# A change to a kernel

A Trainium2 kernel in Tile for eight cores. Each change is traced through the code before it is run; then its result is given, and at the end why.

## The inputs

From the reference program:

~~~python
D_MODEL = 1024
BATCH = 1
SEQ = 1024
DEPTH = 2
LRU_WIDTH = D_MODEL
LRU_BLOCKS = 8
LRU_BLOCK = LRU_WIDTH // LRU_BLOCKS
CONV_WIDTH = 4
LRU_C = 8.0
HEAD_DIM = 64
N_Q_HEADS = D_MODEL // HEAD_DIM
N_KV_HEADS = 2
GQA_GROUP = N_Q_HEADS // N_KV_HEADS
ATTN_WIDTH = N_Q_HEADS * HEAD_DIM
KV_WIDTH = N_KV_HEADS * HEAD_DIM
WINDOW = 128
REL_BUCKETS = 32
REL_MAX_DIST = 128
CHUNK = 128
GMLP_WIDTH = 2 * D_MODEL
GMLP_GROUPS = 8
GMLP_GROUP_DIM = GMLP_WIDTH // GMLP_GROUPS
EPS = 1e-6
N_EVEN = (DEPTH + 1) // 2
N_ODD = DEPTH // 2
IN_A_SPLITS = (LRU_WIDTH, LRU_WIDTH, ATTN_WIDTH, KV_WIDTH, KV_WIDTH, ATTN_WIDTH)
IN_A_WIDTH = sum(IN_A_SPLITS)
OUT_A_WIDTH = LRU_WIDTH + ATTN_WIDTH
IN_C_WIDTH = 3 * GMLP_WIDTH
kernel_name = "hybrid_rglru_swa_sink_chunked_gmlp"
~~~

The reference program's inputs, by name, type and shape, before any split over the cores:

~~~text
x: bfloat16 [1, 1024, 1024]
norm_a: bfloat16 [1, 1024]
w_in_a: bfloat16 [1, 1024, 4352]
conv_w: bfloat16 [1, 4, 1024]
conv_b: bfloat16 [1, 1024]
gate_a_w: bfloat16 [1, 8, 128, 128]
gate_a_b: bfloat16 [1, 1024]
gate_x_w: bfloat16 [1, 8, 128, 128]
gate_x_b: bfloat16 [1, 1024]
lru_lambda: bfloat16 [1, 1024]
q_norm_g: bfloat16 [1, 64]
k_norm_g: bfloat16 [1, 64]
sinks: bfloat16 [1, 16]
w_out_a: bfloat16 [1, 2048, 1024]
rel_bias: bfloat16 [32, 16]
norm_c: bfloat16 [1, 1024]
w_in_c: bfloat16 [1, 1024, 6144]
ln_v_g: bfloat16 [1, 2048]
ln_v_b: bfloat16 [1, 2048]
spatial_w: bfloat16 [1, 8, 128, 128]
spatial_b: bfloat16 [1, 8, 128]
w_out_c: bfloat16 [1, 2048, 1024]
~~~

## The kernel

This version passes the check below.

~~~python
import math
import numpy as np
import ml_dtypes
from concourse import mybir
import concourse.bass as bass
from concourse.replica_groups import get_cc_xor_peer_info
BF = mybir.dt.bfloat16
F32 = mybir.dt.float32
ALU = mybir.AluOpType
ACT = mybir.ActivationFunctionType
AX = mybir.AxisListType
EPS = 1e-6
GROUPS = [list(range(8))]
EIGHT = ("core_a", "core_b", "hbm")
def input_shard_spec():
    return {
        "conv_w": (None, None, EIGHT),
        "conv_b": (None, EIGHT),
        "gate_a_w": (None, EIGHT, None, None),
        "gate_a_b": (None, EIGHT),
        "gate_x_w": (None, EIGHT, None, None),
        "gate_x_b": (None, EIGHT),
        "lru_lambda": (None, EIGHT),
        "ln_v_g": (None, "hbm"),
        "ln_v_b": (None, "hbm"),
        "spatial_w": (None, "hbm", None, None),
        "spatial_b": (None, "hbm", None),
    }
def _tables():
    ident = np.eye(128, dtype=np.float32)
    anti = ident[::-1]
    causal = np.triu(np.ones((128, 128), np.float32))
    consts = np.concatenate([ident, anti, causal], 1)
    w = np.arange(384)
    dist = w - 127
    ok = (dist >= 0) & (dist < 128)
    d = np.where(ok, dist, 0)
    df = np.maximum(d, 1).astype(np.float32)
    large = 16 + (np.log(df / np.float32(16)) / np.float32(math.log(8.0)) * 16).astype(np.int32)
    bucket = np.where(d < 16, d, np.minimum(large, 31))
    hot = np.zeros((33, 384), np.float32)
    hot[bucket[ok], w[ok]] = 1.0
    hot[32, ~ok] = 1.0
    first = np.zeros((8, 1), np.float32)
    first[0] = -1e9
    return consts.astype(ml_dtypes.bfloat16), hot.astype(ml_dtypes.bfloat16), first
def kernel(tc, ins, outs):
    nc = tc.nc
    out = outs[0]
    ins = {k: v[:] for k, v in ins.items()}
    consts_np, hot_np, first_np = _tables()
    consts_d = nc.inline_tensor(consts_np, name="tab_consts")
    hot_d = nc.inline_tensor(hot_np, name="tab_hot")
    first_d = nc.inline_tensor(first_np, name="tab_first")
    V, S, T, P = nc.vector, nc.scalar, nc.tensor, nc.gpsimd
    with tc.sbuf_pool(name="per", bufs=1) as per:
        def st(shape, dt, name):
            return per.tile(shape, dt, name=name)
        stream = []
        DATA = mybir.DependencyInfo(mybir.DependencyClass.Sync, mybir.DependencyReason.DATA)
        def load(dst, src, after=None):
            i = nc.sync.dma_start(out=dst, in_=src)
            if len(stream) >= 4:
                tc.add_manual_dep(i.ins, stream[-4].ins.name, DATA, reason="throttle")
            if after is not None:
                tc.add_manual_dep(i.ins, after.ins.name, DATA, reason="behind the gather")
            stream.append(i)
        E = mybir.EngineType
        man = tc.manual_schedule(engines={E.PE, E.DVE, E.Activation, E.Pool, E.SP})
        man.__enter__()
        x_own = st([128, 1024], BF, "x_own")
        xr = ins["x"][0]
        for arm in tc.SwitchCoreId([E.SP], n=128):
            row = arm.logical % 8 * 128
            nc.sync.dma_start(out=x_own[:], in_=xr[row:row + 128, :])
        woa = [per.tile([128, 2, 1024], BF, name=f"woa{i}", tag=f"woa{i}") for i in range(8)]
        def wslot(name, i):
            return per.tile([128, 8, 512], BF, name=name, tag=f"wic{i}")
        wts = st([128, 4, 128], BF, "wts")
        bst = st([128, 4], F32, "bst")
        ncg = st([128, 8], F32, "ncg")
        ident = st([128, 384], BF, "ident")
        recvL = st([128, 8, 128], BF, "recvL")
        recvA = st([128, 8, 128], BF, "recvA")
        I128 = ident[:, 0:128]
        J128 = ident[:, 128:256]
        causT = ident[:, 256:384]
        S.dma_start(out=ident[:], in_=consts_d[:])
        zero = st([128, 512], BF, "zero")
        V.memset(zero[:], 0.0)
        ready = st([128, 1], F32, "ready")
        S.activation(ready[:], zero[:, 0:1], ACT.Square)
        pool_a_cm = tc.sbuf_pool(name="pa", bufs=1)
        pa = pool_a_cm.__enter__()
        ps_cm = tc.psum_pool(name="psa", bufs=1)
        ps = ps_cm.__enter__()
        def at(shape, dt, name, bufs=1, tag=None):
            return pa.tile(shape, dt, name=name, bufs=bufs, tag=tag or name)
        def bank(dt=F32):
            return ps.tile([128, 512 if dt == F32 else 1024], dt, name="s", tag="s", bufs=4)
        def wide():
            return ps.tile([128, 1024], F32, name="w", tag="w", bufs=2)
        hT = [at([128, 2, 8, 128], BF, f"hT{q}") for q in range(4)]
        kvx = at([128, 640], BF, "kvx")
        recvG = at([128, 8, 128], BF, "recvG")
        coll = tc.collective(replica_groups=GROUPS, shared_outs=[*(t[:] for t in hT), recvL[:], recvG[:], kvx[:]], sems=7, stream="a")
        cc = coll.__enter__()
        w_in = ins["w_in_a"][0].rearrange("(k p) n -> p k n", p=128)
        wkv = at([128, 8, 256], BF, "wkv")
        for q in range(2):
            load(wkv[:, q * 4:q * 4 + 4, :], w_in[:, q * 4:q * 4 + 4, 3072:3328])
        pid = nc.sync.partition_id()
        par = pid % 2
        pm = at([128, 1], F32, "pm")
        wq = [wslot("wq0", 8), wslot("wq1", 0)]
        wa = at([128, 3, 8, 128], BF, "wa")
        def load_q(n, parts):
            for q in parts:
                load(wq[n][:, 2 * q:2 * q + 2], w_in[:, 2 * q:2 * q + 2, 2048 + n * 512:2560 + n * 512])
        def load_a(i, off, after=None):
            load(wa[:, i], w_in[:, :, bass.ds(pid * 128 + off, 128)], after)
        load_q(0, [0, 1, 2, 3])
        prm = at([128, 24], BF, "prm")
        load_a(0, 0)
        for i, nm in enumerate(["conv_b", "gate_a_b", "gate_x_b", "lru_lambda"]):
            nc.sync.dma_start(out=prm[:, 20 + i:21 + i], in_=ins[nm].rearrange("o p -> p o"))
        S.dma_start(out=prm[:, 0:8], in_=ins["norm_a"][0].rearrange("(k p) -> p k", p=128))
        relb = at([33, 16], BF, "relb")
        hot = at([33, 384], BF, "hot")
        V.memset(relb[32:33, :], -1e9)
        S.dma_start(out=relb[0:32, :], in_=ins["rel_bias"])
        S.dma_start(out=hot[:], in_=hot_d[:])
        gw = at([128, 256], BF, "gw")
        gqk = at([128, 2, 64], BF, "gqk")
        P.dma_start(out=gqk[:, 0], in_=ins["q_norm_g"].broadcast_to([128, 64]))
        P.dma_start(out=gqk[:, 1], in_=ins["k_norm_g"].broadcast_to([128, 64]))
        prf = at([128, 8], F32, "prf")
        epst = st([128, 3], F32, "epst")
        V.memset(epst[:, 2:3], -0.5)
        six = st([128, 1], F32, "six")
        V.memset(six[:], 1.0 / 16)
        V.memset(epst[:, 0:1], EPS)
        V.memset(epst[:, 1:2], 64 * EPS)
        V.tensor_scalar(prf[:], prm[:, 0:8], 32.0, None, ALU.mult)
        warm = wide()
        for i in range(11):
            T.matmul(warm[:, 0:512], lhsT=zero[:, 0:128], rhs=zero[:], start=True, stop=True)
        def norm_stats(x, both):
            sq = at([128, 1024], BF, "sq", 1, "t2k")
            ssx = at([128, 2], F32, "ssx", 2)
            rsx = at([128, 1], F32, "rsx", 2)
            S.activation(sq[:, 0:512], x[:, 0:512], ACT.Square, accum_out=ssx[:, 0:1])
            if both:
                V.scalar_tensor_tensor(sq[:, 512:1024], x[:, 512:1024], 1.0, x[:, 512:1024], ALU.mult, ALU.mult, accum_out=ssx[:, 1:2])
            else:
                S.activation(sq[:, 512:1024], x[:, 512:1024], ACT.Square, accum_out=ssx[:, 1:2])
            return ssx, rsx
        def norm_pow(ssx, rsx):
            V.scalar_tensor_tensor(rsx[:], ssx[:, 0:1], 1024 * EPS, ssx[:, 1:2], ALU.add, ALU.add)
            P.tensor_tensor(rsx[:], rsx[:], epst[:, 2:3], ALU.pow)
        def norm_diag(rsx):
            rsl = at([128, 1], F32, "rsl", 2)
            dgx = at([128, 2, 128], BF, "dgx", 2)
            rhi = at([128, 1], BF, "rhi", 2)
            V.tensor_copy(rhi[:], rsx[:])
            V.tensor_scalar(dgx[:, 0, :], I128, rsx[:], None, ALU.mult)
            V.tensor_tensor(rsl[:], rsx[:], rhi[:], ALU.subtract)
            V.tensor_scalar(dgx[:, 1, :], I128, rsl[:], None, ALU.mult)
            return dgx
        def norm_mm(x, dgx, pt, q, n):
            for k in range(n):
                kk = q * n + k
                for c in range(2):
                    T.matmul(pt[:, k, :], lhsT=x[:, kk * 128:(kk + 1) * 128], rhs=dgx[:, c, :], start=(k == 0 and c == 0), stop=(k == n - 1 and c == 1))
        def norm_lo(hi, lo, pts):
            for kk in range(8):
                V.scalar_tensor_tensor(lo[:, kk, :], pts[kk], prf[:, kk:kk + 1], hi[:, kk, :], ALU.mult, ALU.subtract)
        prl = at([128, 16], F32, "prl")
        s2 = at([128, 1], F32, "s2")
        ns2 = at([128, 1], F32, "ns2")
        l1 = at([128, 1], F32, "l1")
        l2 = at([128, 1], F32, "l2")
        hba = at([128, 2], F32, "hba")
        gf = at([128, 64], F32, "gf")
        nsnk = at([128, 16], F32, "nsnk")
        snkf = at([128, 16], F32, "snkf")
        dg = at([128, 4, 128], BF, "dg")
        def derive_1():
            V.tensor_copy(prl[:, 12:16], prm[:, 20:24])
            lam = prl[:, 15:16]
            V.tensor_scalar(l1[:], lam, -1.0, None, ALU.mult)
            V.tensor_tensor(l2[:], l1[:], lam, ALU.min)
            V.tensor_scalar(hba[:], prl[:, 13:15], 0.5, None, ALU.mult)
        def derive_act():
            S.activation(l2[:], l2[:], ACT.Exp)
            S.activation(l2[:], l2[:], ACT.Ln, bias=1.0)
        def derive_2():
            V.tensor_copy(prl[:, 8:12], prm[:, 16:20])
            for k in range(4):
                V.tensor_scalar(dg[:, k, :], I128, prl[:, 8 + k:9 + k], None, ALU.mult)
        def derive_3():
            V.scalar_tensor_tensor(s2[:], l1[:], 0.0, l2[:], ALU.max, ALU.add)
            V.tensor_scalar(ns2[:], s2[:], -8.0, None, ALU.mult)
            V.tensor_scalar(s2[:], s2[:], -4.0, None, ALU.mult)
            V.tensor_copy(prl[:, 0:8], prm[:, 8:16])
            V.tensor_scalar(nsnk[:], snk[:], -1.0, None, ALU.mult)
            V.tensor_copy(snkf[:], snk[:])
            V.tensor_copy(ncg[:], prl[:, 0:8])
        hi_o = at([128, 8, 128], BF, "hi_o")
        lo_o = at([128, 8, 128], BF, "lo_o")
        vt = at([128, 2, 2, 72], BF, "vt")
        V.memset(vt[:, :, :, 64:65], 2.0)
        zaT = at([128, 3 + 1024], BF, "zaT")
        V.memset(zaT[:, 0:3], 0.0)
        so = norm_stats(x_own, True)
        norm_pow(*so)
        dgo = norm_diag(so[1])
        pto = [bank()[:, 0:256].rearrange("p (k t) -> p k t", k=2) for _ in range(4)]
        for q in range(4):
            norm_mm(x_own, dgo, pto[q], q, 2)
            ks = slice(2 * q, 2 * q + 2)
            last_hi = V.tensor_tensor(hi_o[:, ks, :], pto[q], prf[:, ks].unsqueeze(2).broadcast_to([128, 2, 128]), ALU.mult)
            sl = hT[q][:]
            inc = cc.remote_dma_broadcast_einops(sl, hi_o[:, ks, :], remote_sem=cc.sems[q], repeat="R p k t -> S p k R t")
            cc.wait_inc(cc.sems[q], inc, acquire=[sl])
        def queries_mm(pq, n, h, c):
            for k in range(8):
                T.matmul(pq, lhsT=h[:, k, :], rhs=wq[n][:, k, :], start=(k == 0 and c == 0), stop=(k == 7 and c == 1))
        pq0 = wide()[:, 0:512]
        queries_mm(pq0, 0, hi_o, 0)
        pf = wide()
        T.matmul(pf[0:16, 0:384], lhsT=relb[:], rhs=hot[:], start=True, stop=True)
        fb = at([16, 384], BF, "fb")
        fd = nc.dram_tensor("bias_rows", [16, 384], BF)
        norm_lo(hi_o, lo_o, [pto[kk // 2][:, kk % 2] for kk in range(8)])
        V.tensor_copy(fb[:], pf[0:16, 0:384])
        load_a(1, 1024, last_hi)
        nc.sync.dma_start(out=gw[:, 0:128], in_=ins["gate_a_w"][0, 0])
        nc.sync.dma_start(out=gw[:, 128:256], in_=ins["gate_x_w"][0, 0])
        nc.sync.dma_start(out=prm[:, 16:20], in_=ins["conv_w"][0].rearrange("w p -> p w"))
        P.dma_start(out=fd[:], in_=fb[:])
        snk = at([128, 16], BF, "snk")
        P.dma_start(out=snk[:], in_=ins["sinks"][0:1, :].broadcast_to([128, 16]))
        P.dma_start(out=prm[:, 8:16], in_=ins["norm_c"][0].rearrange("(k p) -> p k", p=128))
        bsb = at([128, 4], BF, "bsb")
        wsn = at([128, 4, 128], BF, "wsn")
        nc.sync.dma_start(out=pm[:], in_=first_d[bass.ds(pid, 1), :].broadcast_to([128, 1]))
        bias = at([128, 16, 256], BF, "bias")
        fap = fd[:]
        for q in range(4):
            load(bias[:, 4 * q:4 * q + 4], bass.AP(fap.tensor, q * 4 * 384, [[1, 128], [384, 4], [1, 256]]))
        load_q(1, [0, 1, 2, 3])
        load_a(2, 3328)
        def bias_mask(q):
            V.tensor_scalar(bias[:, 4 * q:4 * q + 4, 128:256], bias[:, 4 * q:4 * q + 4, 128:256], pm[:], None, ALU.add)
        w_oa = ins["w_out_a"][0].rearrange("(k p) n -> p k n", p=128)
        w_ic = ins["w_in_c"][0].rearrange("(k p) n -> p k n", p=128)
        w_oc = ins["w_out_c"][0].rearrange("(k p) n -> p k n", p=128)
        for i in range(8):
            for q in range(2):
                load(woa[i][:, q], w_oa[:, 2 * i + q])
        wic = {}
        def load_c(nm, slot, base, c):
            t = wslot(f"wc_{nm}{c}", slot)
            wic[nm, c] = t
            for q in range(4):
                load(t[:, 2 * q:2 * q + 2], w_ic[:, 2 * q:2 * q + 2, bass.ds(par * 1024 + base + c * 512, 512)])
        kT = at([128, 2, 2, 256], BF, "kT")
        def norm_sq(src, heads):
            w = heads * 64
            sqk = at([128, 512], F32, "sqk", 1, "t2k") if heads == 8 else at([128, 128], F32, "sqk2")
            S.activation(sqk[:, 0:w], src, ACT.Square)
            return sqk
        def norm_red(sqk, heads):
            w = heads * 64
            ss = at([128, 8], F32, "ss", 2)
            V.tensor_reduce(ss[:, 0:heads], sqk[:, 0:w].rearrange("p (a b) -> p a b", a=heads), AX.X, ALU.add)
            V.tensor_scalar(ss[:, 0:heads], ss[:, 0:heads], 64 * EPS, None, ALU.add)
            P.tensor_tensor(ss[:, 0:heads], ss[:, 0:heads], epst[:, 2:3].broadcast_to([128, heads]), ALU.pow)
            return ss[:, 0:heads].unsqueeze(2).broadcast_to([128, heads, 64])
        def inv_norm(src, heads):
            return norm_red(norm_sq(src, heads), heads)
        def keys_hi(hi):
            pk = bank()
            for k in range(8):
                T.matmul(pk[:, 0:256], lhsT=hi[:, k, :], rhs=wkv[:, k, :], start=(k == 0), stop=False)
            return pk
        def keys_lo(pk, lo):
            for k in range(8):
                T.matmul(pk[:, 0:128], lhsT=lo[:, k, :], rhs=wkv[:, k, 0:128], start=False, stop=(k == 7))
        def keys_norm(pk, slot):
            rs = inv_norm(pk[:, 0:128], 2)
            k32 = at([128, 2, 64], F32, "k32", 2)
            kg = at([128, 2, 64], F32, "kg", 2)
            kvs = at([128, 640], BF, "kvs")
            khl = kvs[:, 0:512].rearrange("p (g c a d) -> p g c a d", g=2, c=2, a=2)
            S.copy(kvs[:, 512:640], pk[:, 128:256])
            V.tensor_tensor(kg[:], pk[:, 0:128].rearrange("p (g d) -> p g d", g=2), gf[:].unsqueeze(1).broadcast_to([128, 2, 64]), ALU.mult)
            V.tensor_tensor(k32[:], kg[:], rs, ALU.mult)
            V.tensor_copy(khl[:, :, 0, :, :], k32[:].unsqueeze(2).broadcast_to([128, 2, 2, 64]))
            V.tensor_tensor(khl[:, :, 1, :, :], k32[:].unsqueeze(2).broadcast_to([128, 2, 2, 64]), khl[:, :, 0, :, :], ALU.subtract)
            return kvs, khl
        def keys_t(khl, slot):
            pt = bank()
            for g in range(2):
                for c in range(2):
                    T.matmul(pt[:, (g * 2 + c) * 128:(g * 2 + c + 1) * 128], lhsT=khl[:, g, c].rearrange("p a b -> p (a b)"), rhs=J128, start=True, stop=True)
            V.tensor_copy(kT[:, :, :, slot * 128:(slot + 1) * 128], pt[:].rearrange("p (g c t) -> p g c t", g=2, c=2))
        def values_t(own, prev):
            pv = bank()
            for c, v in enumerate((own, prev)):
                T.matmul(pv[:, c * 128:(c + 1) * 128], lhsT=J128, rhs=v, start=True, stop=True)
            V.tensor_copy(vt[:, :, :, 0:64], pv[:, 0:256].rearrange("p (c g d) -> p c g d", c=2, g=2))
        qT = [at([128, 8, 128], BF, f"qT{n}") for n in range(2)]
        def queries_scale(pq, rs):
            q32 = at([128, 8, 64], F32, "q32", 1)
            V.tensor_tensor(q32[:], pq.rearrange("p (h d) -> p h d", h=8), rs, ALU.mult)
            return q32
        def queries_split(q32):
            qhl = at([128, 8, 2, 64], BF, "qhl", 1)
            V.tensor_copy(qhl[:, :, 0, :], q32[:])
            V.tensor_tensor(qhl[:, :, 1, :], q32[:], qhl[:, :, 0, :], ALU.subtract)
            return qhl
        def queries_t(n, qhl):
            pt = bank(BF)
            for h in range(8):
                T.transpose(pt[:, h * 128:(h + 1) * 128], qhl[:, h].rearrange("p a b -> p (a b)"), I128)
            V.tensor_copy(qT[n][:].rearrange("p h t -> p (h t)"), pt[:])
        def scores(g):
            sc = wide()
            sv = sc[:].rearrange("p (h j) -> p h j", h=4)
            kg = g // 2
            for b in range(2):
                for h in range(2):
                    hd = 4 * g + 2 * b + h
                    for c in range(2):
                        T.matmul(sv[:, 2 * b + h, :], lhsT=qT[hd // 8][:, hd % 8, :], rhs=kT[:, kg, c, :], start=(h == 0 and c == 0), stop=(h == 1 and c == 1))
            return sv
        def softmax_dve(g, sv):
            mx = at([128, 4], F32, "mx", 2)
            es = at([128, 4], F32, "es", 2)
            pe = at([128, 4, 256], BF, "pe", 2)
            hs = slice(4 * g, 4 * g + 4)
            sb = at([128, 4, 256], F32, "sb0", 1, "wkv") if g % 2 == 0 else per.tile([128, 4, 256], F32, name="sb1", tag="wic7")
            for h in range(4):
                V.tensor_tensor_reduce(sb[:, h, :], sv[:, h, :], bias[:, 4 * g + h, :], 1.0, snkf[:, 4 * g + h:4 * g + h + 1], ALU.add, ALU.max, mx[:, h:h + 1])
            V.tensor_scalar(mx[:], mx[:], -1.0, None, ALU.mult)
            P.tensor_tensor(es[:], mx[:], snkf[:, hs], ALU.add)
            return mx, es, pe, sb
        def softmax_act(t):
            mx, es, pe, sb = t
            for h in range(4):
                S.activation(pe[:, h, :], sb[:, h, :], ACT.Exp, bias=mx[:, h:h + 1])
            S.activation(es[:], es[:], ACT.Exp)
            return pe, es
        def softmax(g, sv):
            return softmax_act(softmax_dve(g, sv))
        def probs_t(g, pe, on_act=False):
            pp = bank(BF)
            for h in range(4):
                for c in range(2):
                    T.transpose(pp[:, (h * 2 + c) * 128:(h * 2 + c + 1) * 128], pe[:, h, c * 128:(c + 1) * 128], I128)
            pT = at([128, 4, 2, 128], BF, "pT", 2)
            (S.copy if on_act else V.tensor_copy)(pT[:].rearrange("p h c q -> p (h c q)"), pp[:])
            return pT
        def values(g, pT, es):
            kg = g // 2
            po = bank()
            for h in range(4):
                for c in range(2):
                    T.matmul(po[:, h * 72:h * 72 + 65], lhsT=pT[:, h, c, :], rhs=vt[:, c, kg, 0:65], start=(c == 0), stop=(c == 1))
            pov = po[:, 0:288].rearrange("p (h d) -> p h d", h=4)
            rd = at([128, 4], F32, "rd", 2)
            V.scalar_tensor_tensor(rd[:], es[:], 2.0, pov[:, :, 64], ALU.mult, ALU.add)
            V.reciprocal(rd[:], rd[:])
            V.tensor_tensor(yb[:, g * 256:(g + 1) * 256].rearrange("p (h d) -> p h d", h=4), pov[:, :, 0:64], rd[:].unsqueeze(2).broadcast_to([128, 4, 64]), ALU.mult)
        xa = at([128, 1024], BF, "xa")
        sg = at([128, 1024], BF, "sg")
        ti = at([128, 1024], F32, "ti")
        aa = at([128, 1024], F32, "aa")
        a2 = at([128, 1024], F32, "a2")
        hbuf = a2
        def zmat(m, hh):
            return zpart(bank(), m, hh, range(8))
        def zpart(p, m, hh, ks):
            for k in ks:
                T.matmul(p[:], lhsT=wa[:, m, k, :], rhs=hT[k // 2][:, k % 2, hh * 4:hh * 4 + 4, :], start=(k == 0), stop=(k == 7))
            return p
        def gate_t(p):
            tg = at([128, 512], F32, "tg", 1)
            S.activation(tg[:], p[:], ACT.Tanh, scale=0.5)
            return tg
        def gate_m(p, tg, hh, dst):
            V.scalar_tensor_tensor(dst[:, hh * 512:(hh + 1) * 512], tg[:], 1.0, p[:], ALU.add, ALU.mult)
        def gate(p, hh, dst):
            gate_m(p, gate_t(p), hh, dst)
        def lru_in(hh):
            sl = slice(hh * 512, (hh + 1) * 512)
            pxa = bank()
            for k in range(4):
                T.matmul(pxa[:], lhsT=dg[:, k, :], rhs=zaT[:, hh * 512 + k:hh * 512 + k + 512], start=(k == 0), stop=(k == 3))
            S.activation(xa[:, sl], pxa[:], ACT.Identity, bias=prl[:, 12:13])
        def lru_gates(hh):
            sl = slice(hh * 512, (hh + 1) * 512)
            pri = wide()
            pr = pri[:, 0:512]
            pi = pri[:, 512:1024]
            T.matmul(pr, lhsT=gw[:, 0:128], rhs=xa[:, sl], start=True, stop=True)
            T.matmul(pi, lhsT=gw[:, 128:256], rhs=xa[:, sl], start=True, stop=True)
            tr = aa[:, sl]
            S.activation(tr, pr, ACT.Tanh, bias=hba[:, 0:1], scale=0.5)
            S.activation(ti[:, sl], pi, ACT.Tanh, bias=hba[:, 1:2], scale=0.5)
            S.activation(a2[:, sl], tr, ACT.Exp, bias=ns2[:], scale=ns2[:])
            V.scalar_tensor_tensor(ti[:, sl], ti[:, sl], 1.0, xa[:, sl], ALU.add, ALU.mult)
        def lru_decay(hh):
            tr = aa[:, hh * 512:(hh + 1) * 512]
            S.activation(tr, tr, ACT.Exp, bias=s2[:], scale=s2[:])
        def a2a(dst, src, i):
            inc = cc.remote_dma_broadcast_einops(dst, src, remote_sem=cc.sems[i], rearrange="R p S f -> S p R f")
            cc.wait_inc(cc.sems[i], inc, acquire=[dst])
        yb = at([128, 1024], BF, "yb")
        sgb = at([128, 8, 128], BF, "sgb")
        yT = at([128, 8, 128], BF, "yT")
        yf = yT[:].rearrange("p a b -> p (a b)")
        sgbf = sgb[:].rearrange("p a b -> p (a b)")
        pk1 = keys_hi(hi_o)
        keys_lo(pk1, lo_o)
        V.scalar_tensor_tensor(gf[:], gqk[:, 0], 8.0, gqk[:, 1], ALU.mult, ALU.mult)
        kvs, kh1 = keys_norm(pk1, 1)
        for arm in tc.SwitchCoreId([E.Pool], n=128):
            r = arm.logical % 8
            nxt = (r + 1) % 8
            peer = get_cc_xor_peer_info(arm.logical, r ^ nxt, node_id_4=arm.node_id_4)
            mask = 0
            for bit in [i for i in range(16) if peer.peer_dma_mask >> i & 1][:8]:
                mask |= 1 << bit
            cc.remote_dma(kvx[:], kvs[:], remote_sem=cc.sems[6], pid=peer.peer_pid, routing_id=peer.peer_routing_id, dma_engine_mask=mask)
        cc.wait_inc(cc.sems[6], 8, acquire=[kvx[:]])
        queries_mm(pq0, 0, lo_o, 1)
        sq0 = norm_sq(pq0, 8)
        rs0 = norm_red(sq0, 8)
        derive_1()
        derive_act()
        derive_2()
        pza = wide()
        for q in range(4):
            for hh in range(2):
                for k in (2 * q, 2 * q + 1):
                    T.matmul(pza[:, hh * 512:(hh + 1) * 512], lhsT=wa[:, 0, k, :], rhs=hT[q][:, k % 2, hh * 4:hh * 4 + 4, :], start=(k == 0), stop=(k == 7))
        for hh in range(2):
            S.copy(zaT[:, 3 + hh * 512:515 + hh * 512], pza[:, hh * 512:(hh + 1) * 512])
        q0 = queries_scale(pq0, rs0)
        qh0 = queries_split(q0)
        derive_3()
        kh0 = kvx[:, 0:512].rearrange("p (g c a d) -> p g c a d", g=2, c=2, a=2)
        P.dma_start(out=wsn[:], in_=ins["spatial_w"][0].rearrange("g t s -> t g s"))
        P.dma_start(out=bsb[:], in_=ins["spatial_b"][0].rearrange("g t -> t g"))
        def lru_mul(hh):
            sl = slice(hh * 512, (hh + 1) * 512)
            P.tensor_tensor(ti[:, sl], a2[:, sl], ti[:, sl], ALU.mult)
        def lru_scan(hh):
            sl = slice(hh * 512, (hh + 1) * 512)
            V.tensor_tensor_scan(hbuf[:, sl], aa[:, sl], ti[:, sl], 0.0 if hh == 0 else hbuf[:, 511:512], ALU.mult, ALU.add)
        def lru_out(hh):
            sl = slice(hh * 512, (hh + 1) * 512)
            P.tensor_tensor(yf[:, sl], hbuf[:, sl], sg[:, sl], ALU.mult)
        sc = {}
        sm = {}
        pT = {}
        pg0 = zmat(1, 0)
        lru_in(0)
        lru_in(1)
        queries_t(0, qh0)
        keys_t(kh1, 0)
        keys_t(kh0, 1)
        values_t(kvs[:, 512:640], kvx[:, 512:640])
        for q in range(4):
            bias_mask(q)
        gate(pg0, 0, sg)
        lru_gates(0)
        lru_decay(0)
        pg1 = zmat(1, 1)
        tg1 = gate_t(pg1)
        sc[0] = scores(0)
        s0 = softmax_dve(0, sc[0])
        lru_gates(1)
        S.activation(a2[:], a2[:], ACT.Sqrt, bias=six[:], scale=-1.0 / 16)
        gate_m(pg1, tg1, 1, sg)
        lru_mul(0)
        pq1 = bank()[:]
        queries_mm(pq1, 1, hi_o, 0)
        queries_mm(pq1, 1, lo_o, 1)
        sq1_ = norm_sq(pq1, 8)
        rs1 = norm_red(sq1_, 8)
        lru_mul(1)
        lru_decay(1)
        sm[0] = softmax_act(s0)
        sc[1] = scores(1)
        s1 = softmax_dve(1, sc[1])
        sm[1] = softmax_act(s1)
        pb0 = zmat(2, 0)
        tb0 = gate_t(pb0)
        lru_scan(0)
        lru_out(0)
        q1 = queries_scale(pq1, rs1)
        qh1 = queries_split(q1)
        pb1 = zpart(bank(), 2, 1, range(4))
        pT[0] = probs_t(0, sm[0][0], True)
        lru_scan(1)
        lru_out(1)
        a2a(recvL[:], yT[:], 4)
        queries_t(1, qh1)
        gate_m(pb0, tb0, 0, sgbf)
        zpart(pb1, 2, 1, range(4, 8))
        tb1 = gate_t(pb1)
        values(0, pT[0], sm[0][1])
        sc[2] = scores(2)
        gate_m(pb1, tb1, 1, sgbf)
        pT[1] = probs_t(1, sm[1][0], True)
        sm[2] = softmax(2, sc[2])
        a2a(recvG[:], sgb[:], 5)
        coll.__exit__(None, None, None)
        hx = [st([128, 4, 128], BF, f"hx{n}") for n in range(2)]
        rx2 = st([128, 13], F32, "rx2")
        rx3 = st([128, 12], F32, "rx3")
        yx = [st([128, 4, 128], BF, f"yx{n}") for n in range(2)]
        gat = [st([128, 8, 256], BF, f"gat{n}") for n in range(4)]
        shared = [t[:] for t in (*hx, rx2, rx3, *yx, *gat)]
        oc_cm = tc.collective(replica_groups=GROUPS, shared_outs=shared, sems=10, stream="out")
        oc = oc_cm.__enter__()
        def swap(dst, src, sem):
            for arm in tc.SwitchCoreId([E.Pool], n=128):
                peer = get_cc_xor_peer_info(arm.logical, 1, node_id_4=arm.node_id_4)
                oc.remote_dma(dst, src, remote_sem=oc.sems[sem], pid=peer.peer_pid, routing_id=peer.peer_routing_id, dma_engine_mask=peer.peer_dma_mask)
            oc.wait_inc(oc.sems[sem], 16, acquire=[dst])
        sc[3] = scores(3)
        values(1, pT[1], sm[1][1])
        sm[3] = softmax(3, sc[3])
        pw = bank(BF)
        for g in range(4):
            T.transpose(pw[:, g * 128:(g + 1) * 128], wsn[:, g, :], I128)
        V.tensor_tensor(wts[:], pw[:, 0:512].rearrange("p (g t) -> p g t", g=4), causT.unsqueeze(1).broadcast_to([128, 4, 128]), ALU.mult)
        pacc = [bank()[:], wide()[:, 0:512]]
        def out_a(src, ks, n):
            for k in ks:
                T.matmul(pacc[n], lhsT=src[:, k % 8, :], rhs=woa[k // 2][:, k % 2, n * 512:(n + 1) * 512], start=(k == 0), stop=(k == 15))
        out_a(recvL, range(0, 4), 0)
        pT[2] = probs_t(2, sm[2][0])
        out_a(recvL, range(4, 8), 0)
        values(2, pT[2], sm[2][1])
        pT[3] = probs_t(3, sm[3][0])
        out_a(recvL, range(0, 4), 1)
        def att_t(n):
            py = bank(BF)
            for k in range(4):
                T.transpose(py[:, k * 128:(k + 1) * 128], yb[:, (n * 4 + k) * 128:(n * 4 + k + 1) * 128], I128)
            V.tensor_tensor(recvA[:, n * 4:n * 4 + 4, :], py[:, 0:512].rearrange("p (k t) -> p k t", k=4), recvG[:, n * 4:n * 4 + 4, :], ALU.mult)
        att_t(0)
        values(3, pT[3], sm[3][1])
        out_a(recvL, range(4, 6), 1)
        out_a(recvA, range(8, 12), 0)
        att_t(1)
        out_a(recvL, range(6, 8), 1)
        V.tensor_copy(bst[:], bsb[:])
        load_c("v", 4, 2048, 0)
        load_c("v", 5, 2048, 1)
        load_c("g", 6, 4096, 0)
        load_c("u", 0, 0, 0)
        load_c("g", 8, 4096, 1)
        load_c("u", 7, 0, 1)
        pool_a_cm.__exit__(None, None, None)
        with tc.sbuf_pool(name="pc", bufs=1, reuse_waits="tile") as pc:
            def ct(shape, dt, name, bufs=1):
                return pc.tile(shape, dt, name=name, bufs=bufs)
            woc = [[ct([128, 8, 256], BF, f"woc{i}_{h}") for h in range(2)] for i in range(4)]
            lng = ct([128, 1024], BF, "lng")
            lnb = ct([128, 1024], BF, "lnb")
            P.dma_start(out=lng[:], in_=ins["ln_v_g"].broadcast_to([128, 1024]))
            P.dma_start(out=lnb[:], in_=ins["ln_v_b"].broadcast_to([128, 1024]))
            for h in range(2):
                first_k = (par if h == 0 else (pid + 1) % 2) * 8
                for i in range(4):
                    for q in range(2):
                        load(woc[i][h][:, 4 * q:4 * q + 4], w_oc[:, bass.ds(first_k + 4 * q, 4), i * 256:(i + 1) * 256])
            x1 = ct([128, 1024], F32, "x1")
            x1b = ct([128, 1024], BF, "x1b")
            sq1 = ct([128, 512], BF, "sq1")
            ss1 = ct([128, 2], F32, "ss1")
            hc = [ct([128, 4, 128], BF, f"hc{n}") for n in range(2)]
            def residual_b(n):
                sl = slice(n * 512, (n + 1) * 512)
                V.tensor_tensor(x1b[:, sl], pacc[n], x_own[:, sl], ALU.add)
            def residual_f(n):
                sl = slice(n * 512, (n + 1) * 512)
                V.tensor_tensor(x1[:, sl], pacc[n], x_own[:, sl], ALU.add)
                S.activation(sq1[:], x1[:, sl], ACT.Square, accum_out=ss1[:, n:n + 1])
            def norm_c_t(n):
                ptx = bank(BF)
                for k in range(4):
                    T.transpose(ptx[:, k * 128:(k + 1) * 128], x1b[:, (n * 4 + k) * 128:(n * 4 + k + 1) * 128], I128)
                V.tensor_tensor(hc[n][:], ptx[:, 0:512].rearrange("p (k t) -> p k t", k=4), ncg[:, 4 * n:4 * n + 4].unsqueeze(2).broadcast_to([128, 4, 128]), ALU.mult)
                swap(hx[n][:], hc[n][:], n)
            def zmm(p, h, nm, c, ks):
                for k in ks:
                    T.matmul(p, lhsT=h[k // 4][:, k % 4, :], rhs=wic[nm, c][:, k, :], start=(k == 0), stop=(k == 7))
            out_a(recvA, range(12, 16), 0)
            residual_b(0)
            out_a(recvA, range(8, 12), 1)
            norm_c_t(0)
            out_a(recvA, range(12, 16), 1)
            residual_b(1)
            pvo = [bank(), bank()]
            for c in range(2):
                zmm(pvo[c][:], hc, "v", c, range(0, 4))
                if c == 0:
                    norm_c_t(1)
            residual_f(0)
            residual_f(1)
            m2 = ct([128, 13], F32, "m2")
            m3 = ct([128, 12], F32, "m3")
            rvb = ct([128, 2], F32, "rvb")
            V.tensor_tensor(m2[:, 12:13], ss1[:, 0:1], ss1[:, 1:2], ALU.add)
            V.tensor_scalar(m2[:, 12:13], m2[:, 12:13], 1.0 / 1024, EPS, ALU.mult, ALU.add)
            V.tensor_copy(rvb[:, 0:1], m2[:, 12:13])
            for c in range(2):
                zmm(pvo[c][:], hc, "v", c, range(4, 8))
                V.bn_stats(m2[:, 6 * c:6 * c + 6], pvo[c][:])
            swap(rx2[:], m2[:], 2)
            pvx = [bank(), bank()]
            for c in range(2):
                zmm(pvx[c][:], hx, "v", c, range(8))
                V.bn_stats(m3[:, 6 * c:6 * c + 6], pvx[c][:])
            swap(rx3[:], m3[:], 3)
            hr = ct([128, 2], F32, "hr")
            hr2 = ct([128, 2], F32, "hr2")
            vn = [[ct([128, 512], BF, f"vn{r}{c}") for c in range(2)] for r in range(2)]
            def spatial_stats(r, mine, theirs):
                ag = ct([128, 24], F32, f"ag{r}")
                mv = ct([128, 2], F32, f"mv{r}")
                c1 = ct([128, 1], F32, f"c1{r}")
                c0 = ct([128, 1], F32, f"c0{r}")
                V.tensor_copy(ag[:, 0:12], mine[:, 0:12])
                V.tensor_copy(ag[:, 12:24], theirs[:, 0:12])
                V.bn_aggr(mv[:], ag[:])
                V.scalar_tensor_tensor(c1[:], rvb[:, r:r + 1], EPS, mv[:, 1:2], ALU.mult, ALU.add)
                P.tensor_tensor(c1[:], c1[:], epst[:, 2:3], ALU.pow)
                V.scalar_tensor_tensor(c0[:], mv[:, 0:1], -1.0, c1[:], ALU.mult, ALU.mult)
                return c0, c1
            def spatial_norm(r, st_, pv, engs):
                c0, c1 = st_
                for c in range(2):
                    S.activation(vn[r][c][:], pv[c][:], ACT.Identity, bias=c0[:], scale=c1[:])
                for c in range(2):
                    sl = slice(c * 512, (c + 1) * 512)
                    engs[c].tensor_tensor(vn[r][c][:], vn[r][c][:], lng[:, sl], ALU.mult)
                    engs[c].tensor_tensor(vn[r][c][:], vn[r][c][:], lnb[:, sl], ALU.add)
            V.tensor_copy(rvb[:, 1:2], rx2[:, 12:13])
            spatial_norm(1, spatial_stats(1, m3, rx2), pvx, (V, V))
            P.tensor_tensor(hr[:], rvb[:], epst[:, 2:3].broadcast_to([128, 2]), ALU.pow)
            V.scalar_tensor_tensor(hr2[:], hr[:], 0.5, hr[:], ALU.mult, ALU.mult)
            V.tensor_scalar(hr[:], hr[:], 0.5, None, ALU.mult)
            own_stats = spatial_stats(0, m2, rx3)
            yT2 = [[ct([128, 4, 128], BF, f"yT{r}{c}") for c in range(2)] for r in range(2)]
            yc = [[ct([128, 512], BF, f"yc{r}{c}") for c in range(2)] for r in range(2)]
            def spatial(r, c):
                psg = bank()[:]
                for g in range(2):
                    T.matmul(psg[:, g * 256:(g + 1) * 256], lhsT=wts[:, 2 * c + g, :], rhs=vn[r][c][:, g * 256:(g + 1) * 256], start=True, stop=True)
                return psg
            def gate_c(r, c, tgc, pg):
                V.scalar_tensor_tensor(tgc[:], tgc[:], 1.0, pg, ALU.add, ALU.mult)
            def gate_s(c, psg, tgc, bc):
                for g in range(2):
                    gs = slice(g * 256, (g + 1) * 256)
                    V.scalar_tensor_tensor(bc[:, gs], psg[:, gs], bst[:, 2 * c + g:2 * c + g + 1], tgc[:, gs], ALU.add, ALU.mult)
            def gated(r, c, mid=None):
                tgc = ct([128, 512], F32, "tgc", 2)
                bc = ct([128, 512], F32, "bc", 2)
                wgu = wide()
                pg, pu = wgu[:, 0:512], wgu[:, 512:1024]
                if r:
                    zmm(pg, hx, "g", c, range(8))
                    zmm(pu, hx, "u", c, range(8))
                    S.activation(tgc[:], pg, ACT.Tanh, scale=hr[:, r:r + 1])
                    if mid:
                        mid()
                    psg = spatial(r, c)
                    gate_c(r, c, tgc, pg)
                    gate_s(c, psg, tgc, bc)
                else:
                    pg = bank()[:]
                    zmm(pg, hc, "g", c, range(8))
                    S.activation(tgc[:], pg, ACT.Tanh, scale=hr[:, r:r + 1])
                    gate_c(r, c, tgc, pg)
                    zmm(pu, hc, "u", c, range(4))
                    mid()
                    psg = spatial(r, c)
                    gate_s(c, psg, tgc, bc)
                    zmm(pu, hc, "u", c, range(4, 8))
                V.scalar_tensor_tensor(yc[r][c][:], pu, hr2[:, r:r + 1], bc[:], ALU.mult, ALU.mult)
            def yc_t(r, c):
                pt = bank(BF)
                for k in range(4):
                    T.transpose(pt[:, k * 128:(k + 1) * 128], yc[r][c][:, k * 128:(k + 1) * 128], I128)
                S.copy(yT2[r][c][:], pt[:, 0:512].rearrange("p (k t) -> p k t", k=4))
                if r:
                    swap(yx[c][:], yT2[r][c][:], 4 + c)
            gated(1, 0)
            spatial_norm(0, own_stats, pvo, (V, P))
            gated(1, 1, lambda: yc_t(1, 0))
            gated(0, 0, lambda: yc_t(1, 1))
            gated(0, 1, lambda: yc_t(0, 0))
            ob = ct([128, 1024], BF, "ob")
            ov = out[0].rearrange("(r p) n -> p r n", p=128)
            pieces = [(i * 256, i * 256 + 256) for i in range(4)]
            acc = [wide(), bank(), bank(), wide()]
            def out_c(n, ys, half, ks):
                for k in ks:
                    T.matmul(acc[n][:, 0:256], lhsT=ys[k // 4][:, k % 4, :], rhs=woc[n][half][:, k, :], start=(half == 0 and k == 0), stop=(half == 0 and k == 7))
            for n in range(2):
                out_c(n, yT2[0], 0, range(4))
                out_c(n, yx, 1, range(8))
                if n == 0:
                    yc_t(0, 1)
            for n, (a, b) in enumerate(pieces):
                if n >= 2:
                    out_c(n, yT2[0], 0, range(4))
                    out_c(n, yx, 1, range(8))
                out_c(n, yT2[0], 0, range(4, 8))
                V.tensor_tensor(ob[:, a:b], acc[n][:, 0:256], x1[:, a:b], ALU.add)
            for arm in tc.SwitchCoreId([E.Pool, E.SP], n=128):
                rank = arm.logical % 8
                if rank:
                    peer = get_cc_xor_peer_info(arm.logical, rank, node_id_4=arm.node_id_4)
                    for n, (a, b) in enumerate(pieces):
                        oc.remote_dma(gat[n][:, rank, :], ob[:, a:b], remote_sem=oc.sems[6 + n], pid=peer.peer_pid, routing_id=peer.peer_routing_id, dma_engine_mask=peer.peer_dma_mask)
                else:
                    total = sum(bin(get_cc_xor_peer_info(arm.logical + r, r, node_id_4=arm.node_id_4).peer_dma_mask).count("1") for r in range(1, 8))
                    for n, (a, b) in enumerate(pieces):
                        oc.wait_inc(oc.sems[6 + n], total, acquire=[gat[n][:]])
                        nc.sync.dma_start(out=ov[:, 0, a:b], in_=ob[:, a:b])
                        nc.sync.dma_start(out=ov[:, 1:8, a:b], in_=gat[n][:, 1:8, :])
            oc_cm.__exit__(None, None, None)
        man.__exit__(None, None, None)
        ps_cm.__exit__(None, None, None)
~~~

## The check

Each version is built for the chip and then run in the instruction-level simulator with its race detector on. The run must end, and the outputs must be finite and agree with the reference within bounds. A version can fail by a data race, a semaphore race, a deadlock, NaN or inf, wrong values, a read of memory that it has not written, or a refusal by the build. The simulator fills memory that was never written with NaN and refuses most reads of bytes that still belong to an earlier tile. Tile gives a tile its slot at its first write; tiles of one tag take their slots in the order in which the code first writes them, while other ready work may be reordered; a deadlock over slots is found when the kernel is built. The race detector takes semaphore waits and drains, with what follows from them, as order. Queue order serves between TensorE's matmuls and transposes, except in the row-tile case below; on another engine it does not order a compute instruction's write after an earlier compute instruction's read, whatever the distance. It also counts as data races, when nothing orders them, two engines on one PSUM bank and 32-partition quadrant, reads included; two matmuls from different row tiles of one tiling mode into one bank and quadrant; and two Pool instructions in which different Q7 cores both read or both write the same 16 partitions, the cores being counted from each operand's start partition. A wait on an engine's compute instruction covers its earlier compute instructions. Most reads of SBUF or PSUM bytes last written under another tensor's name are refused, padding included.

## Change 1, to the kernel above

~~~diff
--- before.py
+++ after.py
@@ -6,6 +6,7 @@
 from concourse.replica_groups import get_cc_xor_peer_info
 BF = mybir.dt.bfloat16
 F32 = mybir.dt.float32
+F16 = mybir.dt.float16
 ALU = mybir.AluOpType
 ACT = mybir.ActivationFunctionType
 AX = mybir.AxisListType
@@ -100,8 +101,8 @@
             return ps.tile([128, 512 if dt == F32 else 1024], dt, name="s", tag="s", bufs=4)
         def wide():
             return ps.tile([128, 1024], F32, name="w", tag="w", bufs=2)
-        hT = [at([128, 2, 8, 128], BF, f"hT{q}") for q in range(4)]
-        kvx = at([128, 640], BF, "kvx")
+        hT = [at([128, 2, 8, 128], F16, f"hT{q}") for q in range(4)]
+        kvx = at([128, 384], F16, "kvx")
         recvG = at([128, 8, 128], BF, "recvG")
         coll = tc.collective(replica_groups=GROUPS, shared_outs=[*(t[:] for t in hT), recvL[:], recvG[:], kvx[:]], sems=7, stream="a")
         cc = coll.__enter__()
@@ -159,22 +160,13 @@
             V.scalar_tensor_tensor(rsx[:], ssx[:, 0:1], 1024 * EPS, ssx[:, 1:2], ALU.add, ALU.add)
             P.tensor_tensor(rsx[:], rsx[:], epst[:, 2:3], ALU.pow)
         def norm_diag(rsx):
-            rsl = at([128, 1], F32, "rsl", 2)
-            dgx = at([128, 2, 128], BF, "dgx", 2)
-            rhi = at([128, 1], BF, "rhi", 2)
-            V.tensor_copy(rhi[:], rsx[:])
-            V.tensor_scalar(dgx[:, 0, :], I128, rsx[:], None, ALU.mult)
-            V.tensor_tensor(rsl[:], rsx[:], rhi[:], ALU.subtract)
-            V.tensor_scalar(dgx[:, 1, :], I128, rsl[:], None, ALU.mult)
+            dgx = at([128, 128], BF, "dgx")
+            V.tensor_scalar(dgx[:], I128, rsx[:], None, ALU.mult)
             return dgx
         def norm_mm(x, dgx, pt, q, n):
             for k in range(n):
                 kk = q * n + k
-                for c in range(2):
-                    T.matmul(pt[:, k, :], lhsT=x[:, kk * 128:(kk + 1) * 128], rhs=dgx[:, c, :], start=(k == 0 and c == 0), stop=(k == n - 1 and c == 1))
-        def norm_lo(hi, lo, pts):
-            for kk in range(8):
-                V.scalar_tensor_tensor(lo[:, kk, :], pts[kk], prf[:, kk:kk + 1], hi[:, kk, :], ALU.mult, ALU.subtract)
+                T.matmul(pt[:, k, :], lhsT=x[:, kk * 128:(kk + 1) * 128], rhs=dgx[:], start=(k == 0), stop=(k == n - 1))
         prl = at([128, 16], F32, "prl")
         s2 = at([128, 1], F32, "s2")
         ns2 = at([128, 1], F32, "ns2")
@@ -206,9 +198,8 @@
             V.tensor_scalar(nsnk[:], snk[:], -1.0, None, ALU.mult)
             V.tensor_copy(snkf[:], snk[:])
             V.tensor_copy(ncg[:], prl[:, 0:8])
-        hi_o = at([128, 8, 128], BF, "hi_o")
-        lo_o = at([128, 8, 128], BF, "lo_o")
-        vt = at([128, 2, 2, 72], BF, "vt")
+        hi_o = at([128, 8, 128], F16, "hi_o")
+        vt = at([128, 2, 2, 72], F16, "vt")
         V.memset(vt[:, :, :, 64:65], 2.0)
         zaT = at([128, 3 + 1024], BF, "zaT")
         V.memset(zaT[:, 0:3], 0.0)
@@ -223,16 +214,17 @@
             sl = hT[q][:]
             inc = cc.remote_dma_broadcast_einops(sl, hi_o[:, ks, :], remote_sem=cc.sems[q], repeat="R p k t -> S p k R t")
             cc.wait_inc(cc.sems[q], inc, acquire=[sl])
-        def queries_mm(pq, n, h, c):
+        def queries_mm(pq, n):
             for k in range(8):
-                T.matmul(pq, lhsT=h[:, k, :], rhs=wq[n][:, k, :], start=(k == 0 and c == 0), stop=(k == 7 and c == 1))
+                T.matmul(pq, lhsT=hi_o[:, k, :], rhs=wq[n][:, k, :], start=(k == 0), stop=(k == 7))
         pq0 = wide()[:, 0:512]
-        queries_mm(pq0, 0, hi_o, 0)
+        queries_mm(pq0, 0)
         pf = wide()
         T.matmul(pf[0:16, 0:384], lhsT=relb[:], rhs=hot[:], start=True, stop=True)
         fb = at([16, 384], BF, "fb")
         fd = nc.dram_tensor("bias_rows", [16, 384], BF)
-        norm_lo(hi_o, lo_o, [pto[kk // 2][:, kk % 2] for kk in range(8)])
+        i16 = at([128, 128], F16, "i16")
+        V.tensor_copy(i16[:], I128)
         V.tensor_copy(fb[:], pf[0:16, 0:384])
         load_a(1, 1024, last_hi)
         nc.sync.dma_start(out=gw[:, 0:128], in_=ins["gate_a_w"][0, 0])
@@ -265,7 +257,7 @@
             wic[nm, c] = t
             for q in range(4):
                 load(t[:, 2 * q:2 * q + 2], w_ic[:, 2 * q:2 * q + 2, bass.ds(par * 1024 + base + c * 512, 512)])
-        kT = at([128, 2, 2, 256], BF, "kT")
+        kT = at([128, 2, 256], F16, "kT")
         def norm_sq(src, heads):
             w = heads * 64
             sqk = at([128, 512], F32, "sqk", 1, "t2k") if heads == 8 else at([128, 128], F32, "sqk2")
@@ -275,7 +267,7 @@
             w = heads * 64
             ss = at([128, 8], F32, "ss", 2)
             V.tensor_reduce(ss[:, 0:heads], sqk[:, 0:w].rearrange("p (a b) -> p a b", a=heads), AX.X, ALU.add)
-            V.tensor_scalar(ss[:, 0:heads], ss[:, 0:heads], 64 * EPS, None, ALU.add)
+            V.tensor_scalar(ss[:, 0:heads], ss[:, 0:heads], 64 * EPS, 2.0 ** -20, ALU.add, ALU.mult)
             P.tensor_tensor(ss[:, 0:heads], ss[:, 0:heads], epst[:, 2:3].broadcast_to([128, heads]), ALU.pow)
             return ss[:, 0:heads].unsqueeze(2).broadcast_to([128, heads, 64])
         def inv_norm(src, heads):
@@ -283,49 +275,37 @@
         def keys_hi(hi):
             pk = bank()
             for k in range(8):
-                T.matmul(pk[:, 0:256], lhsT=hi[:, k, :], rhs=wkv[:, k, :], start=(k == 0), stop=False)
+                T.matmul(pk[:, 0:256], lhsT=hi[:, k, :], rhs=wkv[:, k, :], start=(k == 0), stop=(k == 7))
             return pk
-        def keys_lo(pk, lo):
-            for k in range(8):
-                T.matmul(pk[:, 0:128], lhsT=lo[:, k, :], rhs=wkv[:, k, 0:128], start=False, stop=(k == 7))
         def keys_norm(pk, slot):
             rs = inv_norm(pk[:, 0:128], 2)
-            k32 = at([128, 2, 64], F32, "k32", 2)
-            kg = at([128, 2, 64], F32, "kg", 2)
-            kvs = at([128, 640], BF, "kvs")
-            khl = kvs[:, 0:512].rearrange("p (g c a d) -> p g c a d", g=2, c=2, a=2)
-            S.copy(kvs[:, 512:640], pk[:, 128:256])
+            kg = at([128, 2, 64], F32, "kg")
+            kvs = at([128, 384], F16, "kvs")
+            kh = kvs[:, 0:256].rearrange("p (g a d) -> p g a d", g=2, a=2)
+            S.copy(kvs[:, 256:384], pk[:, 128:256])
             V.tensor_tensor(kg[:], pk[:, 0:128].rearrange("p (g d) -> p g d", g=2), gf[:].unsqueeze(1).broadcast_to([128, 2, 64]), ALU.mult)
-            V.tensor_tensor(k32[:], kg[:], rs, ALU.mult)
-            V.tensor_copy(khl[:, :, 0, :, :], k32[:].unsqueeze(2).broadcast_to([128, 2, 2, 64]))
-            V.tensor_tensor(khl[:, :, 1, :, :], k32[:].unsqueeze(2).broadcast_to([128, 2, 2, 64]), khl[:, :, 0, :, :], ALU.subtract)
-            return kvs, khl
-        def keys_t(khl, slot):
+            V.tensor_tensor(kh, kg[:].unsqueeze(2).broadcast_to([128, 2, 2, 64]), rs[:, :, 0:1].unsqueeze(2).broadcast_to([128, 2, 2, 64]), ALU.mult)
+            return kvs, kh
+        def keys_t(kh, slot):
             pt = bank()
             for g in range(2):
-                for c in range(2):
-                    T.matmul(pt[:, (g * 2 + c) * 128:(g * 2 + c + 1) * 128], lhsT=khl[:, g, c].rearrange("p a b -> p (a b)"), rhs=J128, start=True, stop=True)
-            V.tensor_copy(kT[:, :, :, slot * 128:(slot + 1) * 128], pt[:].rearrange("p (g c t) -> p g c t", g=2, c=2))
+                T.matmul(pt[:, g * 128:(g + 1) * 128], lhsT=kh[:, g].rearrange("p a b -> p (a b)"), rhs=J128, start=True, stop=True)
+            V.tensor_copy(kT[:, :, slot * 128:(slot + 1) * 128], pt[:, 0:256].rearrange("p (g t) -> p g t", g=2))
         def values_t(own, prev):
             pv = bank()
             for c, v in enumerate((own, prev)):
                 T.matmul(pv[:, c * 128:(c + 1) * 128], lhsT=J128, rhs=v, start=True, stop=True)
             V.tensor_copy(vt[:, :, :, 0:64], pv[:, 0:256].rearrange("p (c g d) -> p c g d", c=2, g=2))
-        qT = [at([128, 8, 128], BF, f"qT{n}") for n in range(2)]
-        def queries_scale(pq, rs):
-            q32 = at([128, 8, 64], F32, "q32", 1)
-            V.tensor_tensor(q32[:], pq.rearrange("p (h d) -> p h d", h=8), rs, ALU.mult)
-            return q32
-        def queries_split(q32):
-            qhl = at([128, 8, 2, 64], BF, "qhl", 1)
-            V.tensor_copy(qhl[:, :, 0, :], q32[:])
-            V.tensor_tensor(qhl[:, :, 1, :], q32[:], qhl[:, :, 0, :], ALU.subtract)
-            return qhl
-        def queries_t(n, qhl):
-            pt = bank(BF)
-            for h in range(8):
-                T.transpose(pt[:, h * 128:(h + 1) * 128], qhl[:, h].rearrange("p a b -> p (a b)"), I128)
-            V.tensor_copy(qT[n][:].rearrange("p h t -> p (h t)"), pt[:])
+        qT = [at([128, 4, 128], F16, f"qT{n}") for n in range(2)]
+        def queries_norm(pq, rs):
+            qh = at([128, 8, 64], F16, "qh")
+            V.tensor_tensor(qh[:], pq.rearrange("p (h d) -> p h d", h=8), rs, ALU.mult)
+            return qh
+        def queries_t(n, qh):
+            pt = bank(F16)
+            for h in range(4):
+                T.transpose(pt[:, h * 128:(h + 1) * 128], qh[:, 2 * h:2 * h + 2].rearrange("p a b -> p (a b)"), i16[:])
+            V.tensor_copy(qT[n][:].rearrange("p h t -> p (h t)"), pt[:, 0:512])
         def scores(g):
             sc = wide()
             sv = sc[:].rearrange("p (h j) -> p h j", h=4)
@@ -333,8 +313,8 @@
             for b in range(2):
                 for h in range(2):
                     hd = 4 * g + 2 * b + h
-                    for c in range(2):
-                        T.matmul(sv[:, 2 * b + h, :], lhsT=qT[hd // 8][:, hd % 8, :], rhs=kT[:, kg, c, :], start=(h == 0 and c == 0), stop=(h == 1 and c == 1))
+                    half = slice(64 * h, 64 * h + 64)
+                    T.matmul(sv[:, 2 * b + h, :], lhsT=qT[hd // 8][half, hd % 8 // 2, :], rhs=kT[half, kg, :], start=(h == 0), stop=(h == 1))
             return sv
         def softmax_dve(g, sv):
             mx = at([128, 4], F32, "mx", 2)
@@ -424,8 +404,7 @@
         yf = yT[:].rearrange("p a b -> p (a b)")
         sgbf = sgb[:].rearrange("p a b -> p (a b)")
         pk1 = keys_hi(hi_o)
-        keys_lo(pk1, lo_o)
-        V.scalar_tensor_tensor(gf[:], gqk[:, 0], 8.0, gqk[:, 1], ALU.mult, ALU.mult)
+        V.scalar_tensor_tensor(gf[:], gqk[:, 0], 8.0 * 2.0 ** -20, gqk[:, 1], ALU.mult, ALU.mult)
         kvs, kh1 = keys_norm(pk1, 1)
         for arm in tc.SwitchCoreId([E.Pool], n=128):
             r = arm.logical % 8
@@ -436,7 +415,6 @@
                 mask |= 1 << bit
             cc.remote_dma(kvx[:], kvs[:], remote_sem=cc.sems[6], pid=peer.peer_pid, routing_id=peer.peer_routing_id, dma_engine_mask=mask)
         cc.wait_inc(cc.sems[6], 8, acquire=[kvx[:]])
-        queries_mm(pq0, 0, lo_o, 1)
         sq0 = norm_sq(pq0, 8)
         rs0 = norm_red(sq0, 8)
         derive_1()
@@ -449,10 +427,9 @@
                     T.matmul(pza[:, hh * 512:(hh + 1) * 512], lhsT=wa[:, 0, k, :], rhs=hT[q][:, k % 2, hh * 4:hh * 4 + 4, :], start=(k == 0), stop=(k == 7))
         for hh in range(2):
             S.copy(zaT[:, 3 + hh * 512:515 + hh * 512], pza[:, hh * 512:(hh + 1) * 512])
-        q0 = queries_scale(pq0, rs0)
-        qh0 = queries_split(q0)
+        qh0 = queries_norm(pq0, rs0)
         derive_3()
-        kh0 = kvx[:, 0:512].rearrange("p (g c a d) -> p g c a d", g=2, c=2, a=2)
+        kh0 = kvx[:, 0:256].rearrange("p (g a d) -> p g a d", g=2, a=2)
         P.dma_start(out=wsn[:], in_=ins["spatial_w"][0].rearrange("g t s -> t g s"))
         P.dma_start(out=bsb[:], in_=ins["spatial_b"][0].rearrange("g t -> t g"))
         def lru_mul(hh):
@@ -473,7 +450,7 @@
         queries_t(0, qh0)
         keys_t(kh1, 0)
         keys_t(kh0, 1)
-        values_t(kvs[:, 512:640], kvx[:, 512:640])
+        values_t(kvs[:, 256:384], kvx[:, 256:384])
         for q in range(4):
             bias_mask(q)
         gate(pg0, 0, sg)
@@ -488,8 +465,7 @@
         gate_m(pg1, tg1, 1, sg)
         lru_mul(0)
         pq1 = bank()[:]
-        queries_mm(pq1, 1, hi_o, 0)
-        queries_mm(pq1, 1, lo_o, 1)
+        queries_mm(pq1, 1)
         sq1_ = norm_sq(pq1, 8)
         rs1 = norm_red(sq1_, 8)
         lru_mul(1)
@@ -502,8 +478,7 @@
         tb0 = gate_t(pb0)
         lru_scan(0)
         lru_out(0)
-        q1 = queries_scale(pq1, rs1)
-        qh1 = queries_split(q1)
+        qh1 = queries_norm(pq1, rs1)
         pb1 = zpart(bank(), 2, 1, range(4))
         pT[0] = probs_t(0, sm[0][0], True)
         lru_scan(1)
~~~

### Trace

**1. Hunks in order.**
- A dtype name `F16` is added.
- `hT` becomes F16. `kvx` goes from [128,640] BF to [128,384] F16.
- `norm_diag` keeps one bf16 diagonal `dgx` [128,128]. `norm_mm` issues one matmul per k, and `norm_lo` is gone.
- `hi_o` and `vt` become F16, and `lo_o` is gone.
- `queries_mm` makes one pass over `hi_o`.
- A new tile `i16` is written by `V.tensor_copy(i16[:], I128)`.
- `kT` becomes [128,2,256] F16.
- `norm_red` multiplies by 2^-20 before the power.
- Keys: `keys_lo` is gone, `kvs` is [128,384] F16, and `kh` is written in one op.
- Queries: `qT` is [128,4,128] F16, `qh` replaces `q32` and `qhl`, and the transpose uses `bank(F16)` with `i16`.
- `scores`: operands are sliced to `half = slice(64 * h, 64 * h + 64)`, one matmul per head.
- `gf` takes the factor 8·2^-20, and the call sites follow.

**2. Norm and gather.** `norm_mm` with n=2, q=0: k=0 has start=True, k=1 has stop=True, both in the one bank of `pto[0]`, columns 0:128 and 128:256. The start at k=0 clears the bank's bits, so k=1 overwrites its clear columns. The same holds for q=1 and q=3. Each matmul has K=128, so no row tiling arises here. The precision falls to a bf16 rsqrt: one factor per token within 2^-9. For queries and keys that factor divides out in `norm_red`; for the LRU and values it is a small relative error. `hi_o` now rounds to F16, which is finer than bf16, and its values are normalised rows times a gain, well inside F16's range. `hT[q]` and `hi_o` share one dtype in the broadcast.

**3. Did `norm_lo` carry an order something needs?** It was the last reader of `pto`. Now `last_hi` reads each `pto[q]`, and the four "s" slots free after those reads. `pk1 = keys_hi(hi_o)` takes the first of them. That follows the writing order, so no slot cycle appears. On the "w" tag the order is `warm`, `pq0`, `pf`, `pza`: `pf` takes the slot of `warm`, `pza` waits on `fb`, and `pq0` is released after `queries_norm`. The next `wide()` after `pza` is in `lru_gates(0)`, written after both. No cycle.

**4. Scales.** `ss·2^-20` to the power -0.5 is 1024/|q|, so `qh` is at most 1024 in magnitude, finite in F16. For keys, `gf` holds 8·2^-20·gains and `rs` holds 1024/|k|, so `kh` is the unit vector times 8/1024 times gains. The product of both gives 8 times the dot of unit vectors, as before. Values agree in scale.

**5. Key shapes.** `kg[:].unsqueeze(2)` is [128,2,1,64]. `rs[:, :, 0:1].unsqueeze(2)` is [128,2,1,1]. Both broadcast to [128,2,2,64]; `kh` covers `kvs` columns 0:256 and `S.copy` writes 256:384, so all 384 columns are written before the `remote_dma` into `kvx`. `kh0` reads 0:256 and `values_t` reads 256:384. All are inside the tile.

**6. New names and dtypes.** `i16` is written in full before `queries_t(0, qh0)`. `bank(F16)` gives 1024 two-byte columns, 2 KiB, one bank; the transposes write 4·128 columns and `pt[:, 0:512]` reads exactly those. Input, identity and output of the transpose are all F16. Several matmuls mix F16 with bf16, as `lhsT=hi_o` with `wq`. Whether the builder takes a pair of 16-bit types is not stated in the Trainium skill; some risk of a refusal remains. SBUF use shrinks.

**7. `scores`, indices.** `qT[n][:, h]` transposes columns of heads 2h and 2h+1, so partitions 0–63 hold the even head and 64–127 the odd one. For g=0, b=0: h=0 gives hd=0, `half`=0:64, index 0; h=1 gives hd=1, `half`=64:128, index 0. For g=1, b=1, h=1: hd=7, index 3. For g=3, b=1, h=1: hd=15, `qT[1]`, index 3, kg=1. `kT` carries the same keys in both halves because `kh` duplicates along `a`. The arithmetic is right: start at h=0 clears the bank, h=1 overwrites columns with clear bits.

**8. `scores`, array position.** Is TensorE's own queue enough between the two matmuls of one b? The operands now start at partition 0 with K=64, then at 64 with K=64. The Trainium skill's TensorE page takes the row of the tile position from the operands' start partition, so these are row tiles 0 and 64 of the same 64-row tiling mode, and the page says such tiles run concurrently, starting some 4 ns apart.

Banks: `wide()` is 1024 fp32 per partition, two 2 KiB banks. `sv[:, 2 * b + h, :]` is 256 columns.
- b=0: h=0 writes columns 0–255 and h=1 writes 256–511, both in bank 0 of the tile.
- b=1: h=0 writes 512–767 and h=1 writes 768–1023, both in bank 1.

Each output has M=128, so all four quadrants are touched. Thus each b places two writes from different row tiles in one bank and the same quadrants. The PSUM page says different row tiles cannot access one bank at once and that software must synchronise them; it reports a collision error or silently wrong sums. Disjoint columns do not help, since the rule goes by bank and quadrant.

**9. Does something order the pair?** Between h=0 and h=1 of one b there is no other instruction, no wait and no second engine. Tile gives two TensorE instructions queue order only, and the stated check excepts exactly row tiles from that order. The old code used all 128 partitions of `qT` and `kT`, so the exception did not apply to it. The pair recurs for g=0 to 3, twice each, on every schedule and every core.

**10. Remaining places.** `values` reads `vt` F16 with K=128, no tiling. `vt` column 64 comes from the memset with 2.0, columns 0:64 from `values_t`. `cc.wait_inc(cc.sems[6], 8, ...)` counts engines by mask, not bytes, so the smaller `kvx` leaves it intact.

**11. Weighing.** The row-tile pair in `scores(0)` is unordered on every schedule and falls under the PSUM bank conflicts that the detector reports. Ahead of it in time stands only the possible build refusal over mixed 16-bit operands, for which no rule is in evidence. Values, slots and semaphores close. The forecast is a data race, met first in `scores(0)`.

Verdict before the run: it fails with a data race (chance of passing: 4 in 100).

### Result

The version failed with a data race.

~~~text
concourse.bass_interp.WorkerRaceCondition: Worker process crashed during simulation: 1 (exit code 1), 2 (exit code 1), 3 (exit code 1), 4 (exit code 1), 5 (exit code 1), 7 (exit code 1), 8 (exit code 1)
Worker 1 raised bass_rust.PsumBankConflict: PSUM bank conflict (core 0): PE WRITE(w_686) and the earlier PE WRITE(w_686) both use PSUM bank 2, partitions 0-31, and nothing orders them: the earlier instruction is PE instruction #178 and engine PE is only synchronized with PE instructions through #152. PSUM collision: two Tensor Engine matmuls from different row tiles (stationary operands at SBUF partitions 0 and 64, tiling mode 64x128) write the same PSUM bank quadrant (partitions 0-127 and 0-127) without ordering. The PE array runs different row tiles of one tiling mode concurrently; on trn2 t [cut]
Prior Instruction I-687 :  PE Matmult wait:S[DVE_88]>=45 out=[dt.float32@w_686_set:[[1024, 128], [1, 256]]] in=[dt.float16@kT_412_set:[[512, 64], [1, 256]], dt.float16@qT0_413_set:[[512, 64], [1, 128]]] start_tensor_calc=True stop_tensor_calc=False tile_size=(64, 128) tile_position=(0, 0) ldweights=False  layer=timed_kernel
Current Instruction I-688 :  PE Matmult out=[dt.float32@w_686_set+256:[[1024, 128], [1, 256]]] in=[dt.float16@kT_412_set+32768:[[512, 64], [1, 256]], dt.float16@qT0_413_set+32768:[[512, 64], [1, 128]]] start_tensor_calc=False stop_tensor_calc=True tile_size=(64, 128) tile_position=(64, 0) ldweights=False  layer=timed_kernel
Prior Instruction Traceback:
File "kernel.py", line 461, in kernel
sc[0] = scores(0)
File "kernel.py", line 317, in scores
T.matmul(sv[:, 2 * b + h, :], lhsT=qT[hd // 8][half, hd % 8 // 2, :], rhs=kT[half, kg, :], start=(h == 0), stop=(h == 1))
~~~

## Trying a fix

Steps 8 and 9 found it: I-687 at tile_position (0, 0) and I-688 at (64, 0) both write PSUM bank 2 of w_686, unordered. A repair must give each row tile its own bank. Other printed matmul groups do not mix row tiles.

~~~diff
--- before.py
+++ after.py
@@ -315,5 +315,5 @@
                     hd = 4 * g + 2 * b + h
                     half = slice(64 * h, 64 * h + 64)
-                    T.matmul(sv[:, 2 * b + h, :], lhsT=qT[hd // 8][half, hd % 8 // 2, :], rhs=kT[half, kg, :], start=(h == 0), stop=(h == 1))
+                    T.matmul(sv[:, 2 * h + b, :], lhsT=qT[hd // 8][half, hd % 8 // 2, :], rhs=kT[half, kg, :], start=(b == 0), stop=(b == 1))
             return sv
         def softmax_dve(g, sv):
@@ -324,5 +324,5 @@
             sb = at([128, 4, 256], F32, "sb0", 1, "wkv") if g % 2 == 0 else per.tile([128, 4, 256], F32, name="sb1", tag="wic7")
             for h in range(4):
-                V.tensor_tensor_reduce(sb[:, h, :], sv[:, h, :], bias[:, 4 * g + h, :], 1.0, snkf[:, 4 * g + h:4 * g + h + 1], ALU.add, ALU.max, mx[:, h:h + 1])
+                V.tensor_tensor_reduce(sb[:, h, :], sv[:, h % 2 * 2 + h // 2, :], bias[:, 4 * g + h, :], 1.0, snkf[:, 4 * g + h:4 * g + h + 1], ALU.add, ALU.max, mx[:, h:h + 1])
             V.tensor_scalar(mx[:], mx[:], -1.0, None, ALU.mult)
             P.tensor_tensor(es[:], mx[:], snkf[:, hs], ALU.add)
~~~

Row tile 0 now writes only the tile's first bank and row tile 64 only its second. In each bank b=0 starts and b=1 fills the clear columns. The softmax reads slots 0, 2, 1, 3, so heads keep their order. Slot reuse waits for the Vector reads. What remains is the chance that the coarser F16 path, never run to its end, misses the bounds or hides another conflict. Chance of passing: 86 in 100.

The patched version passed the check.

The run confirms that the patch cures the fault in the simulator; the patched version was not run on a chip. "A repair must give each row tile its own bank" is too strong: an order between the two writes would serve as well. The separate banks add no wait and keep the half-array products of the change. The other hunks passed together, so none is proven alone. The code shows no second place to mend.

## Why change 1 failed

The check and the PSUM page give the rule: matmuls from different row tiles of one tiling mode may not write one bank and quadrant unordered, and TensorE queue order does not serve there. Before the change both operands in `scores` covered all 128 partitions, so no two row tiles met there and queue order sufficed.

A chip would be harmed too: the PSUM page measured error 1004 for two such writes at four or more fp32 columns per matmul, and these write 256.

The trace in hindsight. The forecast was right. Steps 8 and 9 decided it, and both hold.

Step 7 closed the flags as right arithmetic ("h=1 overwrites columns with clear bits"); that relies on the clear of h=0 coming before the write of h=1, and step 9 finds nothing that orders the two.

Step 4 is false in "The product of both gives 8 times the dot of unit vectors": `gf` also multiplies by both gains, `gqk[:, 0]` and `gqk[:, 1]`, so it is a gain-weighted dot.

Step 6 left open whether F16 with bf16 operands is refused. The failing run was built and simulated, and the patched version keeps those pairs and passed, so that doubt is settled for the build.

To carry over. When a change slices matmul operands to part of the partitions, derive each matmul's row tile from its start partition and check that matmuls from different row tiles of one tiling mode never write the same PSUM bank and 32-partition quadrant unless something other than queue order orders them.
